# A change to a kernel

A Trainium2 kernel in Tile for eight cores. Each change is traced through the code before it is run; then its result is given, and at the end why.

## The inputs

From the reference program:

~~~python
D_MODEL = 1024
BATCH = 1
SEQ = 1024
DEPTH = 1
CONV_DIM = D_MODEL
CONV_KERNEL = 31
POOL_DIM = D_MODEL
POOL_WINDOWS = (2, 4, 8, 16)
N_POOL_GROUPS = len(POOL_WINDOWS)
POOL_GROUP_DIM = POOL_DIM // N_POOL_GROUPS
POOL_OUT_GROUP_DIM = D_MODEL // N_POOL_GROUPS
D_FF = 2816
FFN_KERNEL = 3
IN_COLS = 2 * CONV_DIM + POOL_DIM + 2 * D_MODEL
EPS = 1e-6
kernel_name = "hybrid_gated_conformer_pool_block"
_drawn_inputs = setup_float32
def setup_float32(seed: int = 0) -> dict:
    key = jax.random.key(0)
    ks = jax.random.split(key, 20)
    f32 = jnp.float32
    nrm = lambda k, shape: jax.random.normal(k, shape, f32)
    L, D = DEPTH, D_MODEL
    return {
        "x": nrm(ks[0], (BATCH, SEQ, D)),
        "w_in": nrm(ks[1], (L, D, IN_COLS)) * D ** -0.5,
        "b_in": nrm(ks[2], (L, IN_COLS)) * 0.02,
        "conv_dw_w": nrm(ks[3], (L, CONV_KERNEL, CONV_DIM)) * CONV_KERNEL ** -0.5,
        "conv_dw_b": nrm(ks[4], (L, CONV_DIM)) * 0.02,
        "conv_ln_g": 1.0 + 0.05 * nrm(ks[5], (L, CONV_DIM)),
        "conv_ln_b": 0.02 * nrm(ks[6], (L, CONV_DIM)),
        "conv_w_out": nrm(ks[7], (L, CONV_DIM, D)) * CONV_DIM ** -0.5,
        "pool_w": nrm(ks[8], (L, N_POOL_GROUPS, POOL_GROUP_DIM, POOL_OUT_GROUP_DIM)) * POOL_GROUP_DIM ** -0.5,
        "pool_scale": 1.0 + 0.05 * nrm(ks[9], (L, D)),
        "mix_w_out": nrm(ks[10], (L, D, D)) * D ** -0.5,
        "norm_mix": 1.0 + 0.05 * nrm(ks[11], (L, D)),
        "ffn_w_up": nrm(ks[12], (L, D, 2 * D_FF)) * D ** -0.5,
        "ffn_dw_w": nrm(ks[13], (L, FFN_KERNEL, 2 * D_FF)) * FFN_KERNEL ** -0.5,
        "ffn_dw_b": nrm(ks[14], (L, 2 * D_FF)) * 0.02,
        "ffn_w_down": nrm(ks[15], (L, D_FF, D)) * D_FF ** -0.5,
        "norm_ffn": 1.0 + 0.05 * nrm(ks[16], (L, D)),
        "norm_final": 1.0 + 0.05 * nrm(ks[17], (D,)),
    }
def setup_float32(seed=0):
    import zlib
    import numpy as np
    out = dict(_drawn_inputs(seed))
    spreads = {}
    factors = {'b_in': 6.445,
     'conv_dw_b': 4.413,
     'conv_ln_g': 2.858,
     'conv_ln_b': 8.0,
     'ffn_dw_b': 4.066,
     'pool_scale': 3.492,
     'norm_ffn': 2.711}
    for name, (base, spread) in spreads.items():
        noise = np.random.default_rng([zlib.crc32(name.encode()), seed]).standard_normal(out[name].shape)
        drawn = base * np.exp(spread * noise) if base else spread * noise
        out[name] = __import__('jax').numpy.asarray(drawn.astype(out[name].dtype))
    for name, factor in factors.items():
        out[name] = (out[name] * factor).astype(out[name].dtype)
    return out
def setup_inputs():
    return {k: jnp.asarray(v).astype(jnp.bfloat16) for k, v in setup_float32(0).items()}
~~~

## The kernel

This version passes the check below. Parts that the changes do not touch are left out, as marked.

~~~python
import concourse.bass as bass
from concourse import mybir
from concourse.libnrt import CoreAddress, get_dma_mask_from_physical, logical_to_physical_core_id
BF = mybir.dt.bfloat16
F32 = mybir.dt.float32
ACT = mybir.ActivationFunctionType
ALU = mybir.AluOpType
ENG = mybir.EngineType
GROUPS = [list(range(8))]
EPS = 1e-6
T = 1024
D = 1024
KW = 31
NS = 36
FM = 256
FX = 384
F0X = 2048
XS = 640
F = 2816
KG = [(0,), (1,), (2, 3), (4, 5), (6, 7)]
XG = [[(0, 4), (1, 5), (2, 6, 3, 7)], [(0, 4, 1, 5), (2, 6, 3, 7)]]
XI = [{k: (g, ks.index(k)) for g, ks in enumerate(gs) for k in ks} for gs in XG]
XK = [0, 4, 1, 5, 2, 6, 3, 7]
KI = {k: (g, ks.index(k)) for g, ks in enumerate(KG) for k in ks}
MESH = ("core_a", "core_b", "hbm")
def input_shard_spec():
    return {
        "conv_dw_w": (None, None, MESH),
        "conv_dw_b": (None, MESH),
    }
def kernel(tc, ins, outs):
    with (
        tc.sbuf_pool(name="sb", bufs=1) as sb,
        tc.sbuf_pool(name="wk", bufs=2) as wk,
        tc.manual_schedule(),
    ):
        steps = _body(tc, tc.nc, ins, outs[0], sb, wk)
        next(steps)
        with tc.psum_pool(name="ps", bufs=8) as psp:
            steps.send((psp, None))
        with tc.psum_pool(name="pacc", bufs=1) as pacc, tc.psum_pool(name="ps2", bufs=5) as psp:
            try:
                steps.send((psp, pacc))
            except StopIteration:
                pass
def _body(tc, nc, ins, out, sb, wk):
    psp, pacc = yield
    def bank(shape, name, dt=F32):
        return psp.tile(shape, dt, tag="ps", name=name)
    epsx = sb.tile([128, 2], F32, name="epsx")
    nc.vector.memset(epsx[:, 0:1], D * EPS)
    nc.vector.memset(epsx[:, 1:2], EPS)
    dum = sb.tile([128, 8], F32, name="dum")
    def preload(func, col, src=None):
        src = epsx[:, 0:1] if src is None else src
        p = src.shape[0]
        nc.scalar.activation(dum[0:p, col:col + 1], src, func, scale=0.0, bias=epsx[0:p, 0:1])
    xo = sb.tile([128, D], BF, name="xo")
    for arm in tc.SwitchCoreId([ENG.SP], n=128):
        rank = arm.logical % 8
        for a, b in ((0, XS), (XS, D)):
            nc.sync.dma_start(out=xo[:, a:b], in_=ins["x"][0, 128 * rank:128 * rank + 128, a:b])
    va0 = sb.tile([8, 128], BF, name="va0")
    nc.scalar.dma_start(out=va0[:], in_=ins["norm_mix"][0].rearrange("(k p) -> k p", p=128))
    cw = sb.tile([KW, 128], BF, name="cw")
    nc.scalar.dma_start(out=cw[:], in_=ins["conv_dw_w"][0])
    preload(ACT.Sqrt, 0)
    wz = sb.tile([128, 512], BF, name="wz")
    nc.vector.memset(wz[:], 0.0)
    def keep_warm(n, name):
        pw = bank([128, 512], name)
        for _ in range(n):
            nc.tensor.matmul(pw[:], lhsT=wz[:, 0:128], rhs=wz[:], start=True, stop=True)
    keep_warm(7, "ps_k0")
    pid_s = nc.sync.partition_id()
    par_s = pid_s % 2
    w_in = ins["w_in"][0].rearrange("(k p) n -> p k n", p=128)
    w_own = [sb.tile([128, 8, 128], BF, name=f"wown{j}") for j in range(3)]
    def load_w(j):
        nc.sync.dma_start(out=w_own[j][:], in_=w_in[:, :, bass.ds(pid_s * 128 + j * 1024, 128)])
    load_w(1)
    load_w(0)
    va1 = sb.tile([6, 128], BF, name="va1")
    b3 = ins["b_in"][0, 0:3072].rearrange("(j r p) -> j r p", r=8, p=128)
    b2 = ins["b_in"][0, 3072:5120].rearrange("(r j p) -> r j p", r=8, p=128)
    nc.sync.dma_start(out=va1[0:3, :], in_=b3[:, bass.ds(pid_s, 1), :].rearrange("j o p -> (j o) p"))
    nc.sync.dma_start(out=va1[3:5, :], in_=b2[bass.ds(pid_s, 1), :, :].rearrange("o j p -> (o j) p"))
    nc.sync.dma_start(out=va1[5:6, :], in_=ins["conv_dw_b"][:])
    ident = sb.tile([128, 128], BF, name="ident")
    nc.gpsimd.memset(ident[:], 0.0)
    nc.gpsimd.affine_select(
# ... lines 92 to 94 left out
    ident32 = sb.tile([128, 128], BF, name="ident32")
    nc.vector.tensor_scalar_mul(ident32[:], ident[:], 32.0)
    hT = [sb.tile([128, 8, len(ks), 128], BF, name=f"hT{g}", tag=f"hT{g}") for g, ks in enumerate(KG)]
    u_ph = sb.tile([128, 4, 256], BF, name="u_ph", tag="u_ph")
    u4 = sb.tile([128, 4, 264], BF, name="u4")
    nc.gpsimd.memset(u4[:, :, 0:8], 0.0)
    snd_p = sb.tile([128, 8, 2, 80], BF, name="snd_p")
    snd_u = sb.tile([128, 8, 128], BF, name="snd_u")
    snd_g = sb.tile([128, 8, 2, 128], BF, name="snd_g", tag="go1")
    rcv_p = sb.tile([128, 8, 2, 80], BF, name="rcv_p")
    rcv_u = sb.tile([128, 8, 128], BF, name="rcv_u")
    rcv_g = sb.tile([128, 8, 2, 128], BF, name="rcv_g", tag="pa1")
    nc.gpsimd.memset(snd_p[:, 0, 0, 0:16], 0.0)
    et = sb.tile([128, 4, NS, 32], BF, name="et", tag="et")
    va_t = sb.tile([128, 8], F32, name="va_t")
    va_b = sb.tile([128, 6], F32, name="va_b")
    def to_columns(dst, src, n):
        pt = bank([128, 64], "ps_t", BF)
        nc.tensor.transpose(pt[:, 0:n], src[0:n, :], ident[0:n, 0:n])
        nc.vector.tensor_copy(dst[:, 0:n], pt[:, 0:n])
    def norm_send(cc, src, ssum, rest, gcol, hs, dst, sems, nm, after=lambda: None):
        sr = sb.tile([128, 2], F32, name=f"sr{nm}")
        nc.scalar.activation(sr[:, 0:1], ssum, ACT.Sqrt, bias=rest)
        after()
        nc.vector.reciprocal(sr[:, 1:2], sr[:, 0:1])
        dt = sb.tile([128, 128], BF, name=f"diag{nm}")
        nc.vector.tensor_scalar_mul(dt[:], ident32[:], sr[:, 1:2])
        pss = []
        for ks in KG:
            ps = bank([128, 2, 128], "ps_x")
            for i, k in enumerate(ks):
                nc.tensor.matmul(
                    ps[:, i, :], lhsT=src[:, 128 * k:128 * k + 128], rhs=dt[:], start=True, stop=True
                )
            pss.append(ps)
        for g, ks in enumerate(KG):
            for i, k in enumerate(ks):
                if g % 2 == 0:
                    nc.vector.tensor_scalar_mul(hs[g][:, i, :], pss[g][:, i, :], gcol(k))
                else:
                    nc.scalar.activation(hs[g][:, i, :], pss[g][:, i, :], ACT.Copy, scale=gcol(k))
            cc.remote_dma_broadcast_einops(
                dst[g][:], hs[g][:], remote_sem=sems[g], repeat="R p k t -> S p R k t"
            )
        for g in range(len(KG)):
            cc.wait_inc(sems[g], 16, acquire=[dst[g][:]])
    def rhs_h(k, h):
        return hT[KI[k][0]][:, 4 * h:4 * h + 4, KI[k][1], :]
    def proj(lhs, h, name):
        ps = bank([128, 512], name)
        for k in range(8):
            nc.tensor.matmul(ps[:], lhsT=lhs(k), rhs=rhs_h(k, h), start=(k == 0), stop=(k == 7))
        return ps
    def uout(h, pg, pv):
        sg = wk.tile([128, 512], BF, name="sg", tag="sg")
        nc.scalar.activation(sg[:], pg[:], ACT.Sigmoid, bias=va_b[:, 1:2])
        nc.vector.scalar_tensor_tensor(
            out=u_ph[:, :, 128 * h:128 * h + 128].rearrange("p q m -> p m q"),
            in0=pv[:].rearrange("p (m q) -> p m q", q=4), scalar=va_b[:, 0:1],
            in1=sg[:].rearrange("p (m q) -> p m q", q=4), op0=ALU.add, op1=ALU.mult,
        )
    cwr = sb.tile([KW, 4, 4, 32], BF, name="cwr")
    rev = sb.tile([KW, 39], BF, name="rev")
# ... lines 158 to 162 left out
    mk = sb.tile([128, 32], BF, name="mk")
# ... lines 164 to 166 left out
    def build_taps():
        ps = bank([128, 4, 39], "ps_w")
        for g in range(4):
            nc.tensor.matmul(
                ps[:, g, :], lhsT=cwr[:, g, :, :].rearrange("k q c -> k (q c)"), rhs=rev[:],
                start=True, stop=True,
            )
        wt = sb.tile([128, 4, NS], F32, name="wt")
        for q in range(4):
            sl = slice(32 * q, 32 * q + 32)
            nc.vector.tensor_copy(wt[sl, :, :], ps[sl, :, 3 - q:39 - q])
        for g in range(4):
            nc.gpsimd.tensor_tensor(
                et[:, g, :, :], mk[:].unsqueeze(1).to_broadcast([128, NS, 32]),
                wt[:, g, :].unsqueeze(2).to_broadcast([128, NS, 32]), ALU.mult,
            )
    def shuffle_in(h):
        ps = bank([128, 4, 128], "ps_si")
        for g in range(4):
            for q in range(4):
                nc.tensor.matmul(
                    ps[32 * q:32 * q + 32, g, :], lhsT=ident[:, 32 * g:32 * g + 32],
                    rhs=u_ph[:, q, 128 * h:128 * h + 128], start=True, stop=True, skip_group_check=True,
                )
        nc.vector.tensor_copy(u4[:, 0:2, 8 + 128 * h:136 + 128 * h], ps[:, 0:2, :])
        nc.scalar.copy(u4[:, 2:4, 8 + 128 * h:136 + 128 * h], ps[:, 2:4, :])
    def conv(h):
        ps = bank([128, 4, 128], "ps_c")
        for g in range(4):
            for j in range(9):
                nc.tensor.matmul(
                    ps[:, g, :], lhsT=et[:, g, 4 * j:4 * j + 4, :].rearrange("p s c -> p (s c)"),
                    rhs=u4[:, g, 8 + 128 * h - j:136 + 128 * h - j], start=(j == 0), stop=(j == 8),
                )
        y4 = wk.tile([128, 4, 128], BF, name="y4", tag="y4")
        nc.vector.tensor_copy(y4[:, 0:2, :], ps[:, 0:2, :])
        nc.scalar.copy(y4[:, 2:4, :], ps[:, 2:4, :])
        return y4
    def shuffle_out(h, y4):
        ps = bank([128, 4, 128], "ps_so")
# ... lines 207 to 214 left out
        if h == 0:
            nc.vector.tensor_scalar_add(dst, src, va_b[:, 5:6])
        else:
            nc.scalar.activation(dst, src, ACT.Identity, bias=va_b[:, 5:6])
    sums = []
    sumt = sb.tile([128, 3200], F32, name="sumt", tag="sumt")
    rcv_pf = rcv_p[:].rearrange("p r x t -> p (r x) t")
    def pool_sum(g):
        prev = sums[g - 1] if g else rcv_pf
        sh = 1 << g
        n = 16 - 4 * g
        lo = 2 * sh - 1
        o = (0, 1280, 2240, 2880)[g]
        cur = sumt[:, o:o + n * 80].rearrange("p (n t) -> p n t", n=n)
        off = 0 if g == 0 else 4
        nc.gpsimd.tensor_tensor(
            cur[:, :, lo:80], prev[:, off:off + n, lo:80], prev[:, off:off + n, lo - sh:80 - sh], ALU.add
        )
        sums.append(cur)
    def pool_fix():
        for g in range(4):
            nc.gpsimd.tensor_tensor(
                sums[g][:, 0:3:2, 16:32], sums[g][:, 0:3:2, 16:32],
                cor[:, g, :].unsqueeze(1).to_broadcast([128, 2, 16]), ALU.mult
            )
    def pool_out(g):
        nc.vector.scalar_tensor_tensor(
            out=pooled[:, 2 * g:2 * g + 2, :].rearrange("p r (x t) -> p (r x) t", x=2),
            in0=sums[g][:, 0:4, 16:80], scalar=1.0 / (2 << g),
            in1=rcv_pf[:, 4 * g:4 * g + 4, 16:80], op0=ALU.mult, op1=ALU.subtract,
        )
    with tc.collective(
        replica_groups=GROUPS, shared_outs=[t[:] for t in hT] + [rcv_p[:], rcv_u[:], rcv_g[:]], sems=8
    ) as cc:
        to_columns(va_t, va0, 8)
        ss = sb.tile([128, 4], F32, name="ss")
        junk = wk.tile([128, D], BF, name="junk", tag="junk")
        nc.scalar.activation(junk[:, 0:XS], xo[:, 0:XS], ACT.Square, accum_out=ss[:, 0:1])
        nc.vector.scalar_tensor_tensor(
            out=junk[:, XS:D], in0=xo[:, XS:D], scalar=1.0, in1=xo[:, XS:D], op0=ALU.mult, op1=ALU.mult,
            accum_out=ss[:, 1:2],
        )
        nc.vector.tensor_scalar_add(ss[:, 2:3], ss[:, 1:2], D * EPS)
        hs0 = [sb.tile([128, len(ks), 128], BF, name=f"hsa{g}", tag=f"hs{g}") for g, ks in enumerate(KG)]
        norm_send(cc, xo, ss[:, 0:1], ss[:, 2:3], lambda k: va_t[:, k:k + 1], hs0, hT, cc.sems[0:5], "a")
        preload(ACT.Sigmoid, 1, hs0[3][:, 1, 0:1])
        identf = sb.tile([128, 128], F32, name="identf")
        nc.vector.tensor_copy(identf[:], ident[:])
        pairf = sb.tile([128, 128], F32, name="pairf")
        for i in range(2):
            nc.vector.tensor_tensor(pairf[:, 64 * i:64 * i + 64], identf[:, 0:64], identf[:, 64:128], ALU.add)
        onesm = sb.tile([128, 128], BF, name="onesm")
        nc.vector.memset(onesm[:], 1.0 / 1024.0)
        onesf = sb.tile([128, 128], F32, name="onesf")
        nc.vector.memset(onesf[:], 1.0)
        nhalf = sb.tile([128, 2], F32, name="nhalf")
        nc.vector.memset(nhalf[:], -0.5)
        corr = sb.tile([128, 8, 4, 16], F32, name="corr")
        io = sb.tile([128, 16], F32, name="io")
# ... lines 274 to 280 left out
        cor = sb.tile([128, 4, 16], F32, name="cor")
        nc.vector.tensor_copy(cor[:], corr[:, bass.ds(pid_v, 1), :, :].rearrange("p o g t -> p (o g) t"))
        hm4 = sb.tile([128, 4], F32, name="hm4")
        nc.vector.memset(hm4[:], 1.0)
        nc.vector.memset(hm4[:, 0:1], 0.0)
        hm = sb.tile([128, 2], F32, name="hm")
        nc.vector.tensor_copy(hm[:, 0:1], hm4[:, bass.ds(pid_v // 2, 1)])
        nc.vector.tensor_scalar(hm[:, 1:2], hm[:, 0:1], -1.0, 1.0, op0=ALU.mult, op1=ALU.add)
        nc.vector.tensor_copy(
            cwr[:], cw[:].rearrange("k (g c) -> k g c", g=4).unsqueeze(2).to_broadcast([KW, 4, 4, 32])
        )
        keep_warm(3, "ps_k1")
        pgv = [[bank([128, 512], "ps_gv") for h in range(2)] for j in range(2)]
        for k in range(8):
            for j in (1, 0):
                for h in range(2):
                    nc.tensor.matmul(
                        pgv[j][h][:], lhsT=w_own[j][:, k, :], rhs=rhs_h(k, h), start=(k == 0), stop=(k == 7)
                    )
            if k == 2:
                to_columns(va_b, va1, 6)
                build_taps()
        vb = sb.tile([24, 128], BF, name="vb")
        w_gab = sb.tile([128, 8, 256], BF, name="w_gab", tag="go0")
        w_p = sb.tile([128, 4, 2, 256], BF, name="w_p", tag="pa0")
        ps_b = sb.tile([128, D], BF, name="ps_b")
        w_u = sb.tile([128, 8, 2, FM], BF, name="w_u")
        vf = sb.tile([4, 2, FM + FX], BF, name="vf")
        gfr = sb.tile([128, 512], BF, name="gfr")
        xe = sb.tile([128, 2, 512], BF, name="xe")
        nc.vector.tensor_copy(w_own[2][0:1, 0, 0:1], hT[4][0:1, 7, 1, 0:1])
        load_w(2)
        nc.sync.dma_start(out=w_gab[:], in_=w_in[:, :, bass.ds(pid_s * 256 + 3072, 256)])
        for i, n in enumerate(("conv_ln_g", "conv_ln_b", "norm_ffn")):
            nc.sync.dma_start(out=vb[8 * i:8 * i + 8, :], in_=ins[n][0].rearrange("(k p) -> k p", p=128))
        def load_full(t, name, parts, which):
            v = ins[name][0].rearrange("(k p) n -> p k n", p=128)
            n = 8 // parts
            for h in which:
                nc.sync.dma_start(out=t[:, n * h:n * h + n, :], in_=v[:, n * h:n * h + n, :])
        nc.sync.dma_start(out=w_p[:], in_=ins["pool_w"][0].rearrange("g (k p) n -> p g k n", p=128))
        nc.sync.dma_start(out=ps_b[:], in_=ins["pool_scale"][0:1, :].to_broadcast([128, D]))
        w_o = sb.tile([128, 8, D], BF, name="w_o", tag="w_o")
        load_full(w_o, "conv_w_out", 4, range(4))
        w_m = sb.tile([128, 8, D], BF, name="w_m", tag="w_m")
        for j in range(2):
            for c0, cols in ((0, bass.ds(pid_s * FM + F * j, FM)), (FM, bass.ds(par_s * FX + F0X + F * j, FX))):
                n = FX if c0 else FM
                nc.sync.dma_start(out=vf[0:3, j, c0:c0 + n], in_=ins["ffn_dw_w"][0, :, cols])
                nc.sync.dma_start(out=vf[3:4, j, c0:c0 + n], in_=ins["ffn_dw_b"][:, cols])
        for e in range(2):
            nc.sync.dma_start(
                out=gfr[64 * e:64 * e + 64, :],
                in_=ins["norm_final"][512 * e:512 * e + 512].unsqueeze(0).to_broadcast([64, 512]),
            )
            for xh in range(2):
# ... lines 337 to 340 left out
        def load_ffn():
            up_v = ins["ffn_w_up"][0].rearrange("(k p) n -> p k n", p=128)
            for k in range(0, 8, 4):
                for j in range(2):
                    nc.sync.dma_start(
                        out=w_u[:, k:k + 4, j, :], in_=up_v[:, k:k + 4, bass.ds(pid_s * FM + F * j, FM)]
                    )
            w_x = sb.tile([128, 8, 2, FX], BF, name="w_x", tag="sumt")
            for j in range(2):
                nc.sync.dma_start(out=w_x[:, :, j, :], in_=up_v[:, :, bass.ds(par_s * FX + F0X + F * j, FX)])
            return w_x
# ... lines 352 to 355 left out
        vb_t = sb.tile([128, 24], F32, name="vb_t")
        to_columns(vb_t, vb, 24)
        vb_c = sb.tile([128, 24], BF, name="vb_c")
        nc.vector.tensor_copy(vb_c[:], vb_t[:])
        lnw = sb.tile([128, 2, 8, 128], BF, name="lnw")
# ... lines 361 to 376 left out
        )
        cc.wait_inc(cc.sems[5], 16, acquire=[rcv_p[:]])
        y0 = conv(0)
        y1 = conv(1)
        def gab(j, h):
            ps = proj(lambda k: w_gab[:, k, 128 * j:128 * j + 128], h, "ps_g")
            nc.scalar.activation(
                snd_g[:, :, j, 64 * h:64 * h + 64], ps[:].rearrange("p (s t) -> p s t", s=8),
                ACT.Sigmoid, bias=va_b[:, 3 + j:4 + j],
            )
# ... lines 387 to 390 left out
        )
        cc.wait_inc(cc.sems[6], 16, acquire=[rcv_u[:]])
        pool_sum(0)
        pool_sum(1)
# ... lines 395 to 399 left out
        sq = sb.tile([128, 8, 128], BF, name="sq", tag="sq")
# ... lines 401 to 411 left out
        cen = sb.tile([128, 8, 128], BF, name="cen")
# ... lines 413 to 419 left out
        st = sb.tile([128, 6], F32, name="st")
# ... lines 421 to 428 left out
        dln = sb.tile([128, 128], F32, name="dln")
# ... lines 430 to 433 left out
        z = sb.tile([128, 8, 128], BF, name="z")
        sz = sb.tile([128, 8, 128], BF, name="sz", tag="sz")
        def silu_in(h):
            c = slice(4 * h, 4 * h + 4)
            nc.vector.tensor_tensor(
                z[:, c, :], cen[:, c, :], pln[:].unsqueeze(1).to_broadcast([128, 4, 128]), ALU.mult
            )
            nc.vector.tensor_tensor(z[:, c, :], z[:, c, :], lnw[:, 1, c, :], ALU.add)
            nc.scalar.activation(sz[:, c, :], z[:, c, :], ACT.Sigmoid)
# ... lines 443 to 447 left out
        )
        cc.wait_inc(cc.sems[7], 16, acquire=[rcv_g[:]])
    for h in range(2):
        c = slice(4 * h, 4 * h + 4)
        nc.vector.tensor_tensor(z[:, c, :], z[:, c, :], sz[:, c, :], ALU.mult)
    pooled = sb.tile([128, 8, 128], BF, name="pooled")
# ... lines 454 to 456 left out
    w_x = load_ffn()
    psp, pacc = yield
    pm = [pacc.tile([128, 512], F32, name=f"ps_m{xh}") for xh in range(2)]
    for xh in range(2):
        nc.tensor.matmul(pm[xh][:], lhsT=ident[:], rhs=xe[:, xh, :], start=True, stop=False, skip_group_check=True)
    def halves(xh, lhs, rhs, last=False):
        for e in range(2):
            nc.tensor.matmul(
                pm[xh][64 * e:64 * e + 64, :], lhsT=lhs, rhs=rhs(512 * e, 512 * e + 512),
                start=False, stop=last, skip_group_check=True,
            )
    gv = rcv_g[:].rearrange("p r j t -> p (r j) t")
    mg = sb.tile([128, 8, 128], BF, name="mg")
    pa = [bank([128, 4, 128], "ps_a") for _ in range(2)]
    def conv_out(q, kh):
        for oo in range(4):
            o = 4 * q + oo
            for k in range(4 * kh, 4 * kh + 4):
                nc.tensor.matmul(
                    pa[q][:, oo, :], lhsT=w_o[:, k, 128 * o:128 * o + 128], rhs=z[:, k, :],
                    start=(k == 0 and oo == 0), stop=(k == 7), skip_group_check=True,
                )
    def gate_a(q):
        t1 = wk.tile([128, 4, 128], BF, name="t1", tag="t1")
        nc.vector.tensor_tensor(t1[:], pa[q][:], gv[:, 4 * q:4 * q + 4, :], ALU.mult)
        return t1
    def pool_mm(q):
# ... lines 484 to 492 left out
        t2 = wk.tile([128, 4, 128], BF, name="t2", tag="t2")
# ... lines 494 to 504 left out
    preload(ACT.Sqrt, 2, sz[:, 7, 0:1])
    def mix(xh, ks):
        for k in ks:
            halves(xh, mg[:, k, 64 * xh:64 * xh + 64], lambda a, b: w_m[:, k, a:b])
    x1b = sb.tile([128, 2, 512], BF, name="x1b")
    s2 = sb.tile([128, 8], F32, name="s2")
    hg = [[sb.tile([128, 8, len(ks), 64], BF, name=f"hg{xh}{g}") for g, ks in enumerate(gs)] for xh, gs in enumerate(XG)]
    hs1 = [[sb.tile([128, len(ks), 64], BF, name=f"hsb{xh}{g}") for g, ks in enumerate(gs)] for xh, gs in enumerate(XG)]
    gcol = vb_t[:, 16:24].rearrange("p (e c) -> p c e", e=2)
    def row_sums(xh, s, col):
        junk = wk.tile([128, 512], BF, name="junk2", tag="junk")
        nc.scalar.activation(junk[:], pm[xh][:], ACT.Square, accum_out=s[:, col:col + 1])
    def row_root(xh, s, col, pn):
        nc.tensor.matmul(pn[:, xh:xh + 1], lhsT=pairf[:], rhs=s[:, col:col + 1], start=True, stop=True)
        nc.scalar.activation(s[:, col + 2:col + 3], pn[:, xh:xh + 1], ACT.Sqrt, bias=epsx[:, 0:1])
        nc.vector.reciprocal(s[:, col + 4:col + 5], s[:, col + 2:col + 3])
    def turn(xh):
        dt = sb.tile([128, 128], BF, name=f"diag{xh}")
        nc.vector.tensor_scalar_mul(dt[:], ident32[:], s2[:, xh + 4:xh + 5])
        res, c = [], 0
        for ks in XG[xh]:
            n = len(ks) // 2
            ps = bank([128, n, 128], "ps_x")
            for i in range(n):
                nc.tensor.matmul(
                    ps[:, i, :], lhsT=x1b[:, xh, 128 * (c + i):128 * (c + i) + 128], rhs=dt[:], start=True, stop=True
                )
            res.append((ps, c, n))
            c += n
        return res
    def send_h(cc, xh, res, s0):
        for g, (ps, c, n) in enumerate(res):
            nc.vector.tensor_tensor(
                hs1[xh][g][:].rearrange("p (c e) t -> p c e t", e=2),
                ps[:].rearrange("p c (e t) -> p c e t", e=2),
                gcol[:, c:c + n, :].unsqueeze(3).to_broadcast([128, n, 2, 64]), ALU.mult,
            )
            cc.remote_dma_broadcast_einops(
                hg[xh][g][:], hs1[xh][g][:], remote_sem=cc.sems[s0 + g], repeat="R p k t -> S p R k t"
            )
    pt = bank([128, 10, 4], "ps_t", BF)
    vf_t = sb.tile([128, 10, 4], F32, name="vf_t")
    for f in range(5):
        for j in range(2):
            nc.tensor.transpose(pt[:, 2 * f + j, :], vf[:, j, 128 * f:128 * f + 128], ident[0:4, 0:4])
    mix(0, range(8))
    row_sums(0, s2, 0)
    nc.vector.tensor_copy(x1b[:, 0, :], pm[0][:])
    pn = bank([128, 2], "ps_n")
    mix(1, range(3))
    with tc.collective(replica_groups=GROUPS, shared_outs=[t[:] for ts in hg for t in ts], sems=5) as cc:
        row_root(0, s2, 0, pn)
        mix(1, range(3, 8))
        ra = turn(0)
        keep_warm(2, "ps_k2")
        send_h(cc, 0, ra, 0)
        row_sums(1, s2, 1)
        nc.vector.tensor_copy(x1b[:, 1, :], pm[1][:])
        row_root(1, s2, 1, pn)
        keep_warm(3, "ps_k3")
        rb = turn(1)
        send_h(cc, 1, rb, 3)
        for g in range(5):
            cc.wait_inc(cc.sems[g], 16, acquire=[(hg[0] + hg[1])[g][:]])
    nc.vector.tensor_copy(vf_t[:], pt[:])
    preload(ACT.Gelu_apprx_tanh, 3, s2[:, 3:4])
    wd_v = ins["ffn_w_down"][0, 0:F0X, :].rearrange("(r f p) n -> f p r n", f=2, p=128)
    w_d0 = [sb.tile([128, len(ks), D], BF, name=f"wd0{g}", tag=f"hT{g}") for g, ks in enumerate(KG)]
    w_d1 = sb.tile([128, 8, D], BF, name="wd1", tag="w_m")
    w_dx = sb.tile([128, 6, D], BF, name="wdx")
    nc.vector.tensor_copy(w_d0[0][0:1, 0, 0:1], hg[1][1][0:1, 7, 3, 0:1])
    for g, ks in enumerate(KG):
        nc.sync.dma_start(out=w_d0[g][:], in_=wd_v[0, :, ks[0]:ks[-1] + 1, :])
    for r in range(0, 8, 4):
        nc.sync.dma_start(out=w_d1[:, r:r + 4, :], in_=wd_v[1, :, r:r + 4, :])
    def load_wdx():
        nc.vector.tensor_copy(w_dx[0:1, 0, 0:1], act[1][0:1, 0, 7, 0:1])
        for i, off in enumerate((par_s * FX + F0X, par_s * (-FX) + (F0X + FX))):
            nc.sync.dma_start(
                out=w_dx[:, 3 * i:3 * i + 3, :],
                in_=ins["ffn_w_down"][0, bass.ds(off, FX), :].rearrange("(x p) n -> p x n", p=128),
            )
    def wd(f, r, a, b):
        if f == 0:
            return w_d0[KI[r][0]][:, KI[r][1], a:b]
        return w_d1[:, r, a:b] if f == 1 else w_dx[:, r, a:b]
    hq = sb.tile([128, 8, 2, 130], BF, name="hq", tag="et")
    def gather_pair():
        prev, own = bass.ds((pid_v // 2 * 2 + 7) % 8, 1), bass.ds(pid_v // 2 * 2, 2)
        o = 0
        for xh in range(2):
            for g, ks in enumerate(XG[xh]):
                k = slice(o % 8, o % 8 + len(ks))
                o += len(ks)
                t = hg[xh][g]
                nc.vector.tensor_copy(
                    hq[:, k, xh, 2:130].rearrange("p k (r t) -> p r k t", r=2), t[:, own, :, :]
                )
                last = t[:, prev, :, 62:64].rearrange("p o k t -> p (o k) t")
                if xh == 0:
                    nc.vector.tensor_scalar_mul(hq[:, k, 0, 0:2], last, hm[:, 0:1])
                    nc.vector.tensor_scalar_mul(hq[:, k, 1, 0:2], t[:, 7, :, 62:64], hm[:, 1:2])
                else:
                    nc.vector.scalar_tensor_tensor(
                        out=hq[:, k, 1, 0:2], in0=last, scalar=hm[:, 0:1], in1=hq[:, k, 1, 0:2],
                        op0=ALU.mult, op1=ALU.add,
                    )
    act = [sb.tile([128, 2, 8, 64], BF, name=f"act{f}", tag=("sq", "sz")[f]) for f in range(2)]
    acts = [sb.tile([128, 2, 8, 64], BF, name=f"acts{f}", tag=("go0", "go1")[f]) for f in range(2)]
    actx = sb.tile([128, 2, 3, 2, 64], BF, name="actx", tag="u_ph")
    actl = sb.tile([128, 3, 2, 64], BF, name="actl", tag="pa1")
    actp = sb.tile([128, 3, 2, 64], BF, name="actp")
    ubt = sb.tile([128, 4 * (2 + T) + 6 * 260], BF, name="ubt", tag="w_o")
    def ub(j, f, h):
        if h is None:
            c = 4 * (2 + T) + (3 * j + f) * 260
            return ubt[:, c:c + 260]
        c = (2 * j + f) * (2 + T)
        return ubt[:, c:c + 2 + T]
    for j in range(2):
        for f in range(2):
            nc.gpsimd.memset(ub(j, f, 0)[:, 0:2], 0.0)
    def up_mm(ps, j, f, h, i):
        k = XK[i]
        if h is None:
            nc.tensor.matmul(
                ps[:, 0:260], lhsT=w_x[:, k, j, 128 * f:128 * f + 128], rhs=hq[:, i, :, :].rearrange("p s t -> p (s t)"),
                start=(i == 0), stop=(i == 7),
            )
        else:
            g, c = XI[h][k]
            nc.tensor.matmul(
                ps[:], lhsT=w_u[:, k, j, 128 * f:128 * f + 128], rhs=hg[h][g][:, :, c, :],
                start=(i == 0), stop=(i == 7),
            )
    def conv3(ps, j, f, h):
        row = 2 * (f + (2 if h is None else 0)) + j
        col = lambda q: vf_t[:, row, q:q + 1]
        b = ub(j, f, h)
        yt = wk.tile([128, 512], F32, name="y", tag="y", bufs=3)
        yb = wk.tile([128, 512], BF, name="yb", tag="yb", bufs=4)
        if h is None:
            y, yo = (t[:, 0:256].rearrange("p (s t) -> p s t", s=2) for t in (yt, yb))
            b = b.rearrange("p (s t) -> p s t", s=2)
            nc.scalar.copy(ub(j, f, h), ps[:, 0:260])
            src = ps[:, 0:260].rearrange("p (s t) -> p s t", s=2)[:, :, 2:130]
            taps = [b[:, :, q:q + 128] for q in range(2)]
        else:
            t0 = 512 * h
            y, yo, src = yt[:], yb[:], ps[:]
            nc.scalar.copy(b[:, t0 + 2:t0 + 514], ps[:])
            taps = [b[:, t0 + q:t0 + q + 512] for q in range(2)]
        nc.scalar.activation(y, src, ACT.Identity, scale=col(2), bias=col(3))
        nc.vector.scalar_tensor_tensor(out=y, in0=taps[1], scalar=col(1), in1=y, op0=ALU.mult, op1=ALU.add)
        nc.vector.scalar_tensor_tensor(out=yo, in0=taps[0], scalar=col(0), in1=y, op0=ALU.mult, op1=ALU.add)
        done[j, f, h] = yb
    half = lambda h: [(j, f, h) for f in range(2) for j in range(2)]
    first = half(0)
    order = first + [(j, f, None) for f in range(3) for j in range(2)] + half(1)
    done = {}
    pss = {g: bank([128, 512], "ps_u") for g in first}
    for i in range(4):
        for g in first:
            up_mm(pss[g], *g, i)
    for g in first:
        for i in range(4, 8):
            up_mm(pss[g], *g, i)
    gather_pair()
    def gelu_gate(f, h):
        n = 256 if h is None else 512
        ge = wk.tile([128, 512], BF, name="ge", tag="ge")
        nc.scalar.activation(ge[:, 0:n], done[0, f, h][:, 0:n], ACT.Gelu_apprx_tanh)
        if h is None:
            nc.vector.tensor_tensor(
                actx[:, :, f, :, :].rearrange("p d s t -> p s d t"),
# ... lines 680 to 682 left out
            return
        eng = nc.gpsimd if h == 0 else nc.vector
        eng.tensor_tensor(act[f][:, h, :, :].rearrange("p s t -> p (s t)"), ge[:], done[1, f, h][:], ALU.mult)
        cc.remote_dma_broadcast_einops(
            acts[f][:, h, :, :], act[f][:, h, :, :], remote_sem=cc.sems[2 * h + f], rearrange="R p S f -> S p R f"
        )
    def own_act(cc):
        nc.vector.tensor_copy(
            actl[:], actx[:, bass.ds(pid_v % 2, 1), :, :, :].rearrange("p o f s t -> p (o f) s t")
        )
        for f in range(2):
            cc.wait_inc(cc.sems[f], 16, acquire=[acts[f][:, 0, :, :]])
        for arm in tc.SwitchCoreId([ENG.Pool], n=128):
            rank, node = arm.logical % 8, arm.node_id_4
            peer = logical_to_physical_core_id(arm.logical - rank + (rank ^ 1), node)
            to = CoreAddress.from_physical(peer)
            cc.remote_dma(
                actp[:], actx[:, (rank ^ 1) % 2, :, :, :], remote_sem=cc.sems[4], pid=to.pnc, routing_id=to.rid,
                dma_engine_mask=get_dma_mask_from_physical(arm.pa.phys, peer),
            )
            cc.wait_inc(
                cc.sems[4], get_dma_mask_from_physical(peer, arm.pa.phys).bit_count(), acquire=[actp[:]]
            )
    s3 = sb.tile([128, 6], F32, name="s3")
    g32 = sb.tile([128, 512], BF, name="g32", tag="z")
    nc.gpsimd.tensor_scalar_mul(g32[:], gfr[:], 32.0)
    with tc.collective(
        replica_groups=GROUPS, shared_outs=[t[:] for t in acts] + [actp[:]], sems=5
    ) as cc:
        late = None
        for g in order:
            if g not in pss:
                pss[g] = bank([128, 512], "ps_u")
                for i in range(8):
                    up_mm(pss[g], *g, i)
            conv3(pss[g], *g)
            if late:
                gelu_gate(*late)
                if late == (1, 0):
                    load_wdx()
                if late == (2, None):
                    own_act(cc)
                late = None
            if g[0] == 1:
                late = g[1:]
        gelu_gate(*late)
        for f in range(2):
            cc.wait_inc(cc.sems[2 + f], 16, acquire=[acts[f][:, 1, :, :]])
    blocks = [(f, r) for f in range(3) for r in range(8 if f < 2 else 6)]
    def down(xh, which):
        for f, r in which:
            if f < 2:
                lhs = acts[f][:, xh, r, :]
            else:
                lhs = (actl if r < 3 else actp)[:, r % 3, xh, :]
            halves(xh, lhs, lambda a, b: wd(f, r, a, b), f == 2 and r == 5)
    senders = [[(1, 4, 1, 0), (4, 8, 1, 1)], [(1, 2, 1, 2), (2, 4, 1, 3), (4, 8, 2, 4)]]
    pieces = [[(0, 0), (1, 0)], [(0, 0), (2, 0), (1, 0), (2, 1)]]
    fin = sb.tile([128, 2, 8, 512], BF, name="fin", tag="w_o")
    x2g = sb.tile([128, 2, 512], F32, name="x2g", tag="pa0")
    yo = sb.tile([128, 2, 512], BF, name="yo", tag="x1b")
    with tc.collective(replica_groups=GROUPS, shared_outs=[fin[:]], sems=6) as cc:
        preload(ACT.Sqrt, 4, act[1][:, 1, 7, 0:1])
        cc.wait_entry_barrier(synchronizes=[fin[:]])
        def norm_out(xh):
            rs = s3[:, xh + 4:xh + 5]
            nc.scalar.activation(yo[:, xh, 0:256], x2g[:, xh, 0:256], ACT.Copy, scale=rs)
            nc.vector.tensor_scalar_mul(yo[:, xh, 256:512], x2g[:, xh, 256:512], rs)
            for arm in tc.SwitchCoreId([ENG.Pool, ENG.SP] + [ENG.Activation] * xh, n=128):
                rank, node = arm.logical % 8, arm.node_id_4
                first = logical_to_physical_core_id(arm.logical - rank, node)
                to = CoreAddress.from_physical(first)
                if rank:
                    _, _, n, s0 = next(s for s in senders[xh] if s[0] <= rank < s[1])
                    w = 512 // n
                    for c in range(n):
                        cc.remote_dma(
                            fin[:, xh, rank, w * c:w * c + w], yo[:, xh, w * c:w * c + w],
                            remote_sem=cc.sems[s0 + c], pid=to.pnc, routing_id=to.rid,
                            dma_engine_mask=get_dma_mask_from_physical(arm.pa.phys, first),
                        )
                    continue
                rows = out[0, 512 * xh:512 * xh + 512, :].rearrange("(R t) n -> t R n", t=64)
                queue = [nc.sync, nc.scalar if xh else nc.sync]
                for e in range(2):
                    queue[e].dma_start(
                        out=rows[:, 0, 512 * e:512 * e + 512], in_=yo[64 * e:64 * e + 64, xh, :]
                    )
                for i, c in pieces[xh]:
                    r0, r1, n, s0 = senders[xh][i]
                    arrivals = sum(
                        get_dma_mask_from_physical(
                            logical_to_physical_core_id(arm.logical + r, node), first
                        ).bit_count() for r in range(r0, r1)
                    )
                    w = 512 // n
                    cc.wait_inc(cc.sems[s0 + c], arrivals, acquire=[fin[:, xh, r0:r1, w * c:w * c + w]])
                    for e in range(2):
                        a = 512 * e + w * c
                        queue[e].dma_start(
                            out=rows[:, r0:r1, a:a + w], in_=fin[64 * e:64 * e + 64, xh, r0:r1, w * c:w * c + w]
                        )
        down(0, blocks)
        row_sums(0, s3, 0)
        nc.vector.tensor_tensor(x2g[:, 0, :], pm[0][:], g32[:], ALU.mult)
        down(1, blocks[:4])
        pn = bank([128, 2], "ps_n")
        row_root(0, s3, 0, pn)
        norm_out(0)
# ... lines 792 to 797 left out
~~~

## The check

Each version is built for the chip and then run in the instruction-level simulator with its race detector on. The run must end, and the outputs must be finite and agree with the reference within bounds. A version can fail by a data race, a semaphore race, a deadlock, NaN or inf, wrong values, a read of memory that it has not written, or a refusal by the build. The simulator fills memory that was never written with NaN and refuses most reads of bytes that still belong to an earlier tile. Tile gives a tile its slot at its first write; tiles of one tag take their slots in the order in which the code first writes them, while other ready work may be reordered; a deadlock over slots is found when the kernel is built.

## Change 1, to the kernel above

~~~diff
--- before.py
+++ after.py
@@ -38,7 +38,7 @@
         next(steps)
         with tc.psum_pool(name="ps", bufs=8) as psp:
             steps.send((psp, None))
-        with tc.psum_pool(name="pacc", bufs=1) as pacc, tc.psum_pool(name="ps2", bufs=5) as psp:
+        with tc.psum_pool(name="pacc", bufs=1) as pacc, tc.psum_pool(name="ps2", bufs=6) as psp:
             try:
                 steps.send((psp, pacc))
             except StopIteration:
@@ -56,10 +56,20 @@
         p = src.shape[0]
         nc.scalar.activation(dum[0:p, col:col + 1], src, func, scale=0.0, bias=epsx[0:p, 0:1])
     xo = sb.tile([128, D], BF, name="xo")
+    w_in = ins["w_in"][0].rearrange("(k p) n -> p k n", p=128)
+    w_own = [sb.tile([128, 8, 128], BF, name=f"wown{j}") for j in range(3)]
+    va1 = sb.tile([6, 128], BF, name="va1")
+    b3 = ins["b_in"][0, 0:3072].rearrange("(j r p) -> j r p", r=8, p=128)
+    b2 = ins["b_in"][0, 3072:5120].rearrange("(r j p) -> r j p", r=8, p=128)
     for arm in tc.SwitchCoreId([ENG.SP], n=128):
         rank = arm.logical % 8
-        for a, b in ((0, XS), (XS, D)):
-            nc.sync.dma_start(out=xo[:, a:b], in_=ins["x"][0, 128 * rank:128 * rank + 128, a:b])
+        nc.sync.dma_start(out=xo[:], in_=ins["x"][0, 128 * rank:128 * rank + 128, :])
+        for j in (1, 0):
+            c = 128 * rank + 1024 * j
+            nc.sync.dma_start(out=w_own[j][:], in_=w_in[:, :, c:c + 128])
+        nc.sync.dma_start(out=va1[0:3, :], in_=b3[:, rank, :])
+        nc.sync.dma_start(out=va1[3:5, :], in_=b2[rank, :, :])
+        nc.sync.dma_start(out=va1[5:6, :], in_=ins["conv_dw_b"][:])
     va0 = sb.tile([8, 128], BF, name="va0")
     nc.scalar.dma_start(out=va0[:], in_=ins["norm_mix"][0].rearrange("(k p) -> k p", p=128))
     cw = sb.tile([KW, 128], BF, name="cw")
@@ -74,18 +84,8 @@
     keep_warm(7, "ps_k0")
     pid_s = nc.sync.partition_id()
     par_s = pid_s % 2
-    w_in = ins["w_in"][0].rearrange("(k p) n -> p k n", p=128)
-    w_own = [sb.tile([128, 8, 128], BF, name=f"wown{j}") for j in range(3)]
     def load_w(j):
         nc.sync.dma_start(out=w_own[j][:], in_=w_in[:, :, bass.ds(pid_s * 128 + j * 1024, 128)])
-    load_w(1)
-    load_w(0)
-    va1 = sb.tile([6, 128], BF, name="va1")
-    b3 = ins["b_in"][0, 0:3072].rearrange("(j r p) -> j r p", r=8, p=128)
-    b2 = ins["b_in"][0, 3072:5120].rearrange("(r j p) -> r j p", r=8, p=128)
-    nc.sync.dma_start(out=va1[0:3, :], in_=b3[:, bass.ds(pid_s, 1), :].rearrange("j o p -> (j o) p"))
-    nc.sync.dma_start(out=va1[3:5, :], in_=b2[bass.ds(pid_s, 1), :, :].rearrange("o j p -> (o j) p"))
-    nc.sync.dma_start(out=va1[5:6, :], in_=ins["conv_dw_b"][:])
     ident = sb.tile([128, 128], BF, name="ident")
     nc.gpsimd.memset(ident[:], 0.0)
     nc.gpsimd.affine_select(
@@ -115,10 +115,10 @@
     def norm_send(cc, src, ssum, rest, gcol, hs, dst, sems, nm, after=lambda: None):
         sr = sb.tile([128, 2], F32, name=f"sr{nm}")
         nc.scalar.activation(sr[:, 0:1], ssum, ACT.Sqrt, bias=rest)
-        after()
         nc.vector.reciprocal(sr[:, 1:2], sr[:, 0:1])
         dt = sb.tile([128, 128], BF, name=f"diag{nm}")
         nc.vector.tensor_scalar_mul(dt[:], ident32[:], sr[:, 1:2])
+        after()
         pss = []
         for ks in KG:
             ps = bank([128, 2, 128], "ps_x")
@@ -246,7 +246,6 @@
     with tc.collective(
         replica_groups=GROUPS, shared_outs=[t[:] for t in hT] + [rcv_p[:], rcv_u[:], rcv_g[:]], sems=8
     ) as cc:
-        to_columns(va_t, va0, 8)
         ss = sb.tile([128, 4], F32, name="ss")
         junk = wk.tile([128, D], BF, name="junk", tag="junk")
         nc.scalar.activation(junk[:, 0:XS], xo[:, 0:XS], ACT.Square, accum_out=ss[:, 0:1])
@@ -256,7 +255,8 @@
         )
         nc.vector.tensor_scalar_add(ss[:, 2:3], ss[:, 1:2], D * EPS)
         hs0 = [sb.tile([128, len(ks), 128], BF, name=f"hsa{g}", tag=f"hs{g}") for g, ks in enumerate(KG)]
-        norm_send(cc, xo, ss[:, 0:1], ss[:, 2:3], lambda k: va_t[:, k:k + 1], hs0, hT, cc.sems[0:5], "a")
+        norm_send(cc, xo, ss[:, 0:1], ss[:, 2:3], lambda k: va_t[:, k:k + 1], hs0, hT, cc.sems[0:5], "a",
+                  after=lambda: to_columns(va_t, va0, 8))
         preload(ACT.Sigmoid, 1, hs0[3][:, 1, 0:1])
         identf = sb.tile([128, 128], F32, name="identf")
         nc.vector.tensor_copy(identf[:], ident[:])
@@ -297,7 +297,7 @@
                     nc.tensor.matmul(
                         pgv[j][h][:], lhsT=w_own[j][:, k, :], rhs=rhs_h(k, h), start=(k == 0), stop=(k == 7)
                     )
-            if k == 2:
+            if k == 1:
                 to_columns(va_b, va1, 6)
                 build_taps()
         vb = sb.tile([24, 128], BF, name="vb")
@@ -550,23 +550,42 @@
     mix(0, range(8))
     row_sums(0, s2, 0)
     nc.vector.tensor_copy(x1b[:, 0, :], pm[0][:])
+    nc.vector.tensor_copy(vf_t[:], pt[:])
     pn = bank([128, 2], "ps_n")
     mix(1, range(3))
+    hq = sb.tile([128, 8, 2, 130], BF, name="hq", tag="et")
+    def up_mm(ps, j, f, h, i):
+        k = XK[i]
+        if h is None:
+            nc.tensor.matmul(
+                ps[:, 0:260], lhsT=w_x[:, k, j, 128 * f:128 * f + 128], rhs=hq[:, i, :, :].rearrange("p s t -> p (s t)"),
+                start=(i == 0), stop=(i == 7),
+            )
+        else:
+            g, c = XI[h][k]
+            nc.tensor.matmul(
+                ps[:], lhsT=w_u[:, k, j, 128 * f:128 * f + 128], rhs=hg[h][g][:, :, c, :],
+                start=(i == 0), stop=(i == 7),
+            )
+    half = lambda h: [(j, f, h) for f in range(2) for j in range(2)]
+    first = half(0)
     with tc.collective(replica_groups=GROUPS, shared_outs=[t[:] for ts in hg for t in ts], sems=5) as cc:
         row_root(0, s2, 0, pn)
-        mix(1, range(3, 8))
+        mix(1, range(3, 6))
         ra = turn(0)
+        mix(1, range(6, 8))
         keep_warm(2, "ps_k2")
         send_h(cc, 0, ra, 0)
         row_sums(1, s2, 1)
         nc.vector.tensor_copy(x1b[:, 1, :], pm[1][:])
         row_root(1, s2, 1, pn)
-        keep_warm(3, "ps_k3")
+        pss = {g: bank([128, 512], "ps_u") for g in first}
+        for g in first:
+            up_mm(pss[g], *g, 0)
         rb = turn(1)
         send_h(cc, 1, rb, 3)
         for g in range(5):
             cc.wait_inc(cc.sems[g], 16, acquire=[(hg[0] + hg[1])[g][:]])
-    nc.vector.tensor_copy(vf_t[:], pt[:])
     preload(ACT.Gelu_apprx_tanh, 3, s2[:, 3:4])
     wd_v = ins["ffn_w_down"][0, 0:F0X, :].rearrange("(r f p) n -> f p r n", f=2, p=128)
     w_d0 = [sb.tile([128, len(ks), D], BF, name=f"wd0{g}", tag=f"hT{g}") for g, ks in enumerate(KG)]
@@ -588,7 +607,6 @@
         if f == 0:
             return w_d0[KI[r][0]][:, KI[r][1], a:b]
         return w_d1[:, r, a:b] if f == 1 else w_dx[:, r, a:b]
-    hq = sb.tile([128, 8, 2, 130], BF, name="hq", tag="et")
     def gather_pair():
         prev, own = bass.ds((pid_v // 2 * 2 + 7) % 8, 1), bass.ds(pid_v // 2 * 2, 2)
         o = 0
@@ -624,19 +642,6 @@
     for j in range(2):
         for f in range(2):
             nc.gpsimd.memset(ub(j, f, 0)[:, 0:2], 0.0)
-    def up_mm(ps, j, f, h, i):
-        k = XK[i]
-        if h is None:
-            nc.tensor.matmul(
-                ps[:, 0:260], lhsT=w_x[:, k, j, 128 * f:128 * f + 128], rhs=hq[:, i, :, :].rearrange("p s t -> p (s t)"),
-                start=(i == 0), stop=(i == 7),
-            )
-        else:
-            g, c = XI[h][k]
-            nc.tensor.matmul(
-                ps[:], lhsT=w_u[:, k, j, 128 * f:128 * f + 128], rhs=hg[h][g][:, :, c, :],
-                start=(i == 0), stop=(i == 7),
-            )
     def conv3(ps, j, f, h):
         row = 2 * (f + (2 if h is None else 0)) + j
         col = lambda q: vf_t[:, row, q:q + 1]
@@ -658,12 +663,9 @@
         nc.vector.scalar_tensor_tensor(out=y, in0=taps[1], scalar=col(1), in1=y, op0=ALU.mult, op1=ALU.add)
         nc.vector.scalar_tensor_tensor(out=yo, in0=taps[0], scalar=col(0), in1=y, op0=ALU.mult, op1=ALU.add)
         done[j, f, h] = yb
-    half = lambda h: [(j, f, h) for f in range(2) for j in range(2)]
-    first = half(0)
     order = first + [(j, f, None) for f in range(3) for j in range(2)] + half(1)
     done = {}
-    pss = {g: bank([128, 512], "ps_u") for g in first}
-    for i in range(4):
+    for i in range(1, 4):
         for g in first:
             up_mm(pss[g], *g, i)
     for g in first:
@@ -736,9 +738,8 @@
             else:
                 lhs = (actl if r < 3 else actp)[:, r % 3, xh, :]
             halves(xh, lhs, lambda a, b: wd(f, r, a, b), f == 2 and r == 5)
-    senders = [[(1, 4, 1, 0), (4, 8, 1, 1)], [(1, 2, 1, 2), (2, 4, 1, 3), (4, 8, 2, 4)]]
-    pieces = [[(0, 0), (1, 0)], [(0, 0), (2, 0), (1, 0), (2, 1)]]
-    fin = sb.tile([128, 2, 8, 512], BF, name="fin", tag="w_o")
+    senders = [[(1, 4, 0, 0), (4, 8, 0, 1)], [(1, 2, 0, 2), (2, 4, 0, 3), (4, 8, 1, 4)]]
+    fin = sb.tile([128, 2, 4, D], BF, name="fin", tag="w_o")
     x2g = sb.tile([128, 2, 512], F32, name="x2g", tag="pa0")
     yo = sb.tile([128, 2, 512], BF, name="yo", tag="x1b")
     with tc.collective(replica_groups=GROUPS, shared_outs=[fin[:]], sems=6) as cc:
@@ -748,40 +749,41 @@
             rs = s3[:, xh + 4:xh + 5]
             nc.scalar.activation(yo[:, xh, 0:256], x2g[:, xh, 0:256], ACT.Copy, scale=rs)
             nc.vector.tensor_scalar_mul(yo[:, xh, 256:512], x2g[:, xh, 256:512], rs)
-            for arm in tc.SwitchCoreId([ENG.Pool, ENG.SP] + [ENG.Activation] * xh, n=128):
+            for arm in tc.SwitchCoreId([ENG.Pool, ENG.SP], n=128):
                 rank, node = arm.logical % 8, arm.node_id_4
                 first = logical_to_physical_core_id(arm.logical - rank, node)
                 to = CoreAddress.from_physical(first)
                 if rank:
-                    _, _, n, s0 = next(s for s in senders[xh] if s[0] <= rank < s[1])
-                    w = 512 // n
-                    for c in range(n):
+                    _, _, by_e, s0 = next(s for s in senders[xh] if s[0] <= rank < s[1])
+                    p = 64 * (rank % 2)
+                    for e in range(2):
                         cc.remote_dma(
-                            fin[:, xh, rank, w * c:w * c + w], yo[:, xh, w * c:w * c + w],
-                            remote_sem=cc.sems[s0 + c], pid=to.pnc, routing_id=to.rid,
+                            fin[p:p + 64, xh, rank // 2, 512 * e:512 * e + 512], yo[64 * e:64 * e + 64, xh, :],
+                            remote_sem=cc.sems[s0 + by_e * e], pid=to.pnc, routing_id=to.rid,
                             dma_engine_mask=get_dma_mask_from_physical(arm.pa.phys, first),
                         )
                     continue
-                rows = out[0, 512 * xh:512 * xh + 512, :].rearrange("(R t) n -> t R n", t=64)
-                queue = [nc.sync, nc.scalar if xh else nc.sync]
+                rows = out[0, 512 * xh:512 * xh + 512, :].rearrange("(i p) n -> p i n", p=128)
                 for e in range(2):
-                    queue[e].dma_start(
-                        out=rows[:, 0, 512 * e:512 * e + 512], in_=yo[64 * e:64 * e + 64, xh, :]
+                    nc.sync.dma_start(
+                        out=rows[0:64, 0, 512 * e:512 * e + 512], in_=yo[64 * e:64 * e + 64, xh, :]
                     )
-                for i, c in pieces[xh]:
-                    r0, r1, n, s0 = senders[xh][i]
+                for r0, r1, by_e, s0 in senders[xh]:
                     arrivals = sum(
                         get_dma_mask_from_physical(
                             logical_to_physical_core_id(arm.logical + r, node), first
                         ).bit_count() for r in range(r0, r1)
                     )
-                    w = 512 // n
-                    cc.wait_inc(cc.sems[s0 + c], arrivals, acquire=[fin[:, xh, r0:r1, w * c:w * c + w]])
-                    for e in range(2):
-                        a = 512 * e + w * c
-                        queue[e].dma_start(
-                            out=rows[:, r0:r1, a:a + w], in_=fin[64 * e:64 * e + 64, xh, r0:r1, w * c:w * c + w]
-                        )
+                    for c in range(1 + by_e):
+                        cols = slice(512 * c, 512 * c + 512) if by_e else slice(0, D)
+                        cc.wait_inc(cc.sems[s0 + c], arrivals * (2 - by_e), acquire=[fin[:, xh, r0 // 2:r1 // 2, cols]])
+                        if r0 == 1:
+                            nc.sync.dma_start(out=rows[64:128, 0, cols], in_=fin[64:128, xh, 0, cols])
+                        if r1 > 2:
+                            i0 = (r0 + 1) // 2
+                            nc.sync.dma_start(
+                                out=rows[:, i0:r1 // 2, cols], in_=fin[:, xh, i0:r1 // 2, cols]
+                            )
         down(0, blocks)
         row_sums(0, s3, 0)
         nc.vector.tensor_tensor(x2g[:, 0, :], pm[0][:], g32[:], ALU.mult)
~~~

### Trace

1. The diff, hunk by hunk:
- `ps2` goes from 5 to 6 slots.
- The `w_own[1]`, `w_own[0]` and `va1` loads move into the SP switch with constant `rank`, where the two `x` loads become one.
- The old register-indexed loads go.
- `after()` moves below `diag`.
- `to_columns(va_t, ...)` becomes that callback.
- `to_columns(va_b)` and `build_taps` move from k == 2 to k == 1.
- The `vf_t` copy moves ahead of the `hg` collective. `hq`, `up_mm`, `half` and `first` move up. `mix(1, ...)` is split around `turn(0)`. `keep_warm(3, "ps_k3")` is replaced by four `ps_u` banks and `up_mm(pss[g], *g, 0)`.
- The later loop starts at `range(1, 4)`.
- `fin` becomes `[128, 2, 4, D]`, with new senders, new waits and SP-only stores.

2. PSUM space. `pacc` holds `ps_m0` and `ps_m1` at one slot each, so 2 banks. `ps2` now holds 6. The sum is 8, and the Trainium skill's PSUM page gives 8 banks of 2 KiB per partition. It fits exactly, and the first phase's `ps` pool of 8 has closed by then.

3. First loads. For rank 0, c = 1024 then 0; for rank 7, c = 1920 then 896. These equal `pid_s * 128 + j * 1024` for j = 1, 0. `b3[:, rank, :]` is [3, 128]. `b2` has 2048 elements with r = 8 and p = 128, so j = 2 and `b2[rank, :, :]` is [2, 128]. The destinations `va1[0:3]`, `[3:5]` and `[5:6]` match. `load_w(2)` still finds `pid_s`, `w_in` and `w_own`. All three names are defined before use.

4. Does `va_t` still exist before it is read? `gcol(k)` reads `va_t[:, k:k + 1]` in the second loop of `norm_send`. `after()` now runs before `pss = []`, so the transpose and copy precede those reads. `after` inserts a PE transpose ahead of the `ps_x` matmuls; it needs only `va0` and `ident`. Banks taken are `ps_t` and five `ps_x`, within eight slots. Moving the `va_b` work to k == 1 uses `va1`, `cwr` and `rev`, which are written above it; four `ps_gv` banks plus `ps_t` and `ps_w` make six.

5. `vf_t` moved up. `pt` is filled by ten transposes before `mix(0, range(8))`, and the copy now follows those. `conv3` reads `vf_t` far later. The move also releases the `pt` slot earlier, which matters next.

6. Slots of `ps2` from `pt` on, taken as a rotation: `pt`, `pn`, three `ps_x` of `turn(0)` (`XG[0]` has three groups), `ps_k2`. That is six. The four `ps_u` then need the slots of `pt` (released by the moved copy), `pn` (released by the Sqrt in `row_root(1, ...)`, written before), and `ps_x` 0 and 1 (released by the multiplies in `send_h(cc, 0, ra, 0)`, written before). `turn(1)` needs two more: `ps_x` 2 and `ps_k2`. Each releaser is ahead in program order and none needs a later PE result, so no slot cycle appears. The next `ps_u` of the `order` loop can take the two `turn(1)` banks after `send_h(cc, 1, ...)`.

7. The split mix. `mix(1, range(3, 6))`, `turn(0)`, `mix(1, range(6, 8))` still covers k = 3..7 once each. `turn(0)` writes `ps_x` banks with `start=True`; its zero region is its own bank, so `pm[1]` keeps its bits. `row_sums(1, ...)` comes after the last mix matmul.

8. The new early `up_mm`. For i = 0, `k = XK[0]` = 0. All four entries of `first` have h = 0: (0,0,0), (1,0,0), (0,1,0), (1,1,0). `XI[0][0]` is (0, 0), so the moving operand is `hg[0][0][:, :, 0, :]`: all eight source ranks' blocks of chunk 0. `w_u` is loaded by `load_ffn`, so the stationary side has a writer.

9. Who writes `hg[0][0]` before that read? Only `cc.remote_dma_broadcast_einops(hg[xh][g][:], hs1[xh][g][:], remote_sem=cc.sems[s0 + g], ...)` with xh = 0, g = 0, s0 = 0, executed on all eight cores. Seven of the eight blocks come from other cores. Their arrival is announced on `cc.sems[0]`.

10. Which wait covers it? `cc.wait_inc(cc.sems[g], 16, acquire=[(hg[0] + hg[1])[g][:]])`, g = 0 giving `hg[0][0]`. In the new text this loop comes after `up_mm(pss[g], *g, 0)`, after `rb = turn(1)` and after `send_h(cc, 1, rb, 3)`. No other line waits on `cc.sems[0]` of this collective. Before the change the first `up_mm` sat after the whole `with` block, hence after all five waits.

11. Could something else order the read? The matmuls follow `row_root(1, ...)` on PE, which depends on this core's own `pm[1]`, `s2` and ACT. The `ps_u` slots depend on this core's `send_h` multiplies. The issue of this core's own broadcast is earlier too. None of these is fed by another core's data. The DMA page of the Trainium skill says the ordering a kernel author has is the completion semaphore; issue order gives none. Even if the local broadcast were tracked as a writer of `hg[0][0]`, its completion would say nothing about the other seven cores' writes.

12. Could the data be there by luck? The same page puts a DMA's fixed cost at about 2 µs, while only a Square over 512 columns, a copy and the small root matmul lie between the send and the read. The bytes may well be unwritten NaN when PE reads them, and cores may also be skewed. Whichever comes first in time, the remote write and the local read stay unordered.

13. The later loops. `range(1, 4)` and `range(4, 8)` cover i = 1..7, with `start` on i = 0 and `stop` on i = 7; the count is right and those reads follow the waits. `hq` is first written in `gather_pair`, before its use with h None.

14. The final exchange. Rank r goes to partitions 64·(r % 2), index r // 2, and row 128i + p equals 64r + t. For xh = 0, ranks 1–3 put both e on sem 0, and the wait is `arrivals * 2`; ranks 4–7 use sem 1 likewise. For xh = 1, rank 1 uses sem 2, ranks 2–3 sem 3, and ranks 4–7 sems 4 and 5 by e, with factor 1. Six semaphores suffice. Stores: (1, 4) writes the half-row block 64:128 and i = 1; (1, 2) writes the half-row block 64:128; (2, 4) writes i = 1; (4, 8) writes i = 2, 3. Rank 0's half comes from `yo`, so the unfilled `fin[0:64, xh, 0]` is never stored. `fin` keeps 8192 elements per partition.

15. Parts of `pool_mm`, `gelu_gate` and `shuffle_out` are left out; nothing above rests on them.

16. Weighing: the slots, loads and final exchange close. The moved `up_mm(pss[g], *g, 0)` reads `hg[0][0]` while remote writes to it are still announced only by a later wait. The missing order holds on every schedule; reading never-written bytes depends on timing. The forecast is a data race on `hg[0][0]`, with an unwritten read as the next likeliest form.

Verdict before the run: it fails with a data race (chance of passing: 5 in 100).

### Result

The version failed with a data race.

~~~text
concourse.bass_interp.WorkerRaceCondition: Worker process crashed during simulation: 1 (exit code 1), 4 (exit code 1)
Worker 1 raised bass_rust.RaceCondition: Multi-core race on hg00_1536: prior op issued by core 0, current op issued by core 0 (detected on core 0)
READ(hg00_1536) without proper synchronization with prior op WRITE(hg00_1536) that updates collective_0_88 to 18, but this READ only waited on collective_0_88 >= 16.
Prior Instruction I-1614 :  PL RemoteDMABroadcastHostgenTriggerAnt wait:S[monotonic_255]>=R[Pool_monotonic_255_cnt] out=[dt.bfloat16@hg00_1536_set:[[1024, 128], [1, 1024]]] in=[dt.bfloat16@hsb00_1541_set:[[128, 128], [1, 128]]] contiguous_bytes=256 remote_sem=101 remote_sem_name=collective_0_88 local_sem_update=SyncUpdate(sync_type='semaphore', id=123, ant_name='DMAHOSTGEN2_88', update_mode='sem-add-imm', update_value=16, update_reg=None) src_stride_d=0 src_stride_i=262144 src_stride_j=0 dst_stride_s=256 dst_stride_i=262144 dst_stride_j=0 dim_i=128 dim_j=1 dst_shared=False cce=0 cce_dtype=0 re [cut]
Current Instruction I-1629 :  PE Matmult wait:S[DMAHOSTGEN1_88]>=48 out=[dt.float32@ps_u_1625_set:[[512, 128], [1, 512]]] in=[dt.bfloat16@hg00_1536_set:[[1024, 128], [128, 8], [1, 64]], dt.bfloat16@w_u_1081_set:[[4096, 128], [1, 128]]] start_tensor_calc=True stop_tensor_calc=False tile_size=(128, 128) tile_position=(0, 0) ldweights=False  update:S[PE_88]++1 layer=timed_kernel
Prior Instruction Traceback:
File "kernel.py", line 43, in kernel
steps.send((psp, pacc))
File "kernel.py", line 578, in _body
send_h(cc, 0, ra, 0)
File "kernel.py", line 542, in send_h
cc.remote_dma_broadcast_einops(
~~~

## Trying a fix

Steps 9 and 10 found it: PE Matmult I-1629 reads `hg00_1536`, written by broadcast I-1614. `collective_0_88` likely stands at 16 from `norm_send`; one sender's +2 makes 18, and all eight make 32. The repair must declare slot 0's wait before the early `up_mm`.

~~~diff
--- before.py
+++ after.py
@@ -580,4 +580,5 @@
         nc.vector.tensor_copy(x1b[:, 1, :], pm[1][:])
         row_root(1, s2, 1, pn)
+        cc.wait_inc(cc.sems[0], 16, acquire=[hg[0][0][:]])
         pss = {g: bank([128, 512], "ps_u") for g in first}
         for g in first:
@@ -585,5 +586,5 @@
         rb = turn(1)
         send_h(cc, 1, rb, 3)
-        for g in range(5):
+        for g in range(1, 5):
             cc.wait_inc(cc.sems[g], 16, acquire=[(hg[0] + hg[1])[g][:]])
     preload(ACT.Gelu_apprx_tanh, 3, s2[:, 3:4])
~~~

The four early matmuls read only `hg[0][0]`, so they now wait for its full count; slots 1 to 4 keep one wait each. By default `wait_inc` holds no engine. PE waits ahead of `turn(1)`, but every core issues its group 0 send before that, without peer data, so no cycle forms. The six `ps2` slots are unchanged. The remaining risk is a fault in the reworked final exchange, which the race stopped short of; its counts and ranges agree on paper. Chance of passing: 88 in 100.

The patched version passed the check.

The run confirms that one declaration for slot 0, moved ahead of the early `up_mm`, closes the race, and that the final exchange passes; the patched version was not run on a chip. It cures the fault and keeps the early matmuls. It gives up an overlap: `turn(1)` stands behind them on PE, so it too waits for the slowest peer. In the forecast, "without peer data" is false: `pm[0]` likely carries peers' `rcv_g` through `gate_a` and left-out lines. No peer's `hg` data is needed, so no cycle forms.

## Why change 1 failed

By default `wait_inc` only declares a coming count, and of this core's accesses of the acquired buffer only the later ones wait for it; this is settled from the tools' source. In the original passing kernel, the first `up_mm` followed the whole `with` block, so all five declarations stood before it.

On a chip the harm is real: the matmul's printed wait is only on `DMAHOSTGEN1_88`, and the DMA page gives the completion semaphore as the only ordering, so it can multiply blocks that have not landed. That harm is not run.

The trace in hindsight. The forecast of a data race was right, and steps 9 and 10 decide it. Step 11 is false in "None of these is fed by another core's data": `gate_a` multiplies by `gv`, a view of `rcv_g`, so `mg` and `pm[1]` likely carry peers' earlier data (the lines that write `mg` are left out). The right statement is that none waits for an `hg` arrival. Step 12 is false in "only a Square over 512 columns, a copy and the small root matmul": `row_root` also runs a Sqrt and a reciprocal, and `send_h` still has the multiplies and sends of its groups 1 and 2 after the send of group 0. The first result leaves open whether the bytes were unwritten. The second form, an unwritten read, is closed in the patched version by the same declaration for slot 0, since the early matmuls take no receive buffer but `hg[0][0]`.

To carry over. When a read of a collective's receive buffer is moved earlier, check that the `wait_inc` that acquires that buffer still stands before the read in the code, since only later accesses wait for the count.
